# A change to a kernel

A Trainium2 kernel in Tile. Each change is traced through the code before it is run; then its result is given, and at the end why.

## The inputs

From the reference program:

~~~python
D_MODEL = 1024
BATCH = 1
SEQ = 1024
DEPTH = 1
RET_HEADS = 4
RET_DK = 256
RET_DV = 512
RET_CHUNK = 128
RET_QK_W = RET_HEADS * RET_DK
RET_V_W = RET_HEADS * RET_DV
ATT_GROUPS = ((128, 1), (512, 4), (2048, 16))
N_ATT_GROUPS = len(ATT_GROUPS)
ATT_HEADS_PER_GROUP = 4
ATT_HEAD_DIM = 128
ATT_GROUP_W = ATT_HEADS_PER_GROUP * ATT_HEAD_DIM
N_ATT_HEADS = N_ATT_GROUPS * ATT_HEADS_PER_GROUP
REL_BUCKETS = 32
REL_MAX_DIST = 2048
D_FF = 4 * D_MODEL
N_BRANCHES = 2
RMS_EPS = 1e-6
GN_EPS = 1e-5
ROPE_BASE = 10000.0
IN_SIZES = ([RET_QK_W, RET_QK_W, RET_V_W, RET_V_W]
            + [ATT_GROUP_W] * (3 * N_ATT_GROUPS)
            + [D_MODEL] * N_BRANCHES)
IN_COLS = sum(IN_SIZES)
IN_OFFSETS = [sum(IN_SIZES[:i + 1]) for i in range(len(IN_SIZES) - 1)]
kernel_name = "hybrid_retention_dilated_attn_block"
_drawn_inputs = setup_inputs
def setup_inputs(seed: int = 0) -> dict:
    key = jax.random.key(seed)
    ks = jax.random.split(key, 18)
    nrm = jax.random.normal
    f32 = jnp.float32
    return {
        "x": nrm(ks[0], (BATCH, SEQ, D_MODEL), f32),
        "c": nrm(ks[1], (BATCH, D_MODEL), f32),
        "w_ada": nrm(ks[2], (DEPTH, D_MODEL, 6 * D_MODEL), f32) * D_MODEL ** -0.5,
        "b_ada": nrm(ks[3], (DEPTH, 6 * D_MODEL), f32) * 0.02,
        "norm1_g": 1.0 + 0.02 * nrm(ks[4], (DEPTH, D_MODEL), f32),
        "w_in": nrm(ks[5], (DEPTH, D_MODEL, IN_COLS), f32) * D_MODEL ** -0.5,
        "rel_bias": nrm(ks[6], (REL_BUCKETS, N_ATT_HEADS), f32) * 0.5,
        "ret_gn_g": 1.0 + 0.02 * nrm(ks[7], (DEPTH, RET_V_W), f32),
        "ret_gn_b": 0.02 * nrm(ks[8], (DEPTH, RET_V_W), f32),
        "w_ret_out": nrm(ks[9], (DEPTH, RET_V_W, D_MODEL), f32) * RET_V_W ** -0.5,
        "w_att_out": nrm(ks[10], (DEPTH, ATT_GROUP_W, D_MODEL), f32) * ATT_GROUP_W ** -0.5,
        "w_o": nrm(ks[11], (DEPTH, D_MODEL, D_MODEL), f32) * D_MODEL ** -0.5,
        "norm2_g": 1.0 + 0.02 * nrm(ks[12], (DEPTH, D_MODEL), f32),
        "w_ff1": nrm(ks[13], (DEPTH, D_MODEL, D_FF), f32) * D_MODEL ** -0.5,
        "w_ff2": nrm(ks[14], (DEPTH, D_FF, D_MODEL), f32) * D_FF ** -0.5,
        "norm_f_g": 1.0 + 0.02 * nrm(ks[15], (D_MODEL,), f32),
    }
def setup_inputs(seed=0):
    import zlib
    import numpy as np
    out = dict(_drawn_inputs(seed))
    spreads = {}
    factors = {'norm1_g': 5.291,
     'ret_gn_g': 21.418,
     'ret_gn_b': 21.525,
     'norm2_g': 13.749,
     'norm_f_g': 21.063,
     'rel_bias': 14.762}
    for name, (base, spread) in spreads.items():
        noise = np.random.default_rng([zlib.crc32(name.encode()), seed]).standard_normal(out[name].shape)
        drawn = base * np.exp(spread * noise) if base else spread * noise
        out[name] = __import__('jax').numpy.asarray(drawn.astype(out[name].dtype))
    for name, factor in factors.items():
        out[name] = (out[name] * factor).astype(out[name].dtype)
    return out
~~~

## The kernel

This version passes the check below. Parts that the changes do not touch are left out, as marked.

~~~python
import itertools
import math
from contextlib import ExitStack
import numpy as np
import concourse.bass as bass
import concourse.tile as tile
from concourse import mybir
from concourse._compat import with_exitstack
F32 = mybir.dt.float32
F32R = mybir.dt.float32r
AF = mybir.ActivationFunctionType
ALU = mybir.AluOpType
AX = mybir.AxisListType
P = 128
D = 1024
S = 1024
NK = D // P
H = 4
C = 128
NC = S // C
# ... lines 21 to 61 left out
                raw = self.pool.tile([P, 1024], F32, tag="raw", name=f"raw{i}")
# ... lines 63 to 106 left out
def block_kernel(ctx, tc, io, stop=None, dbg=None):
# ... lines 108 to 113 left out
    wraw = ctx.enter_context(tc.tile_pool(name="wraw", bufs=3))
    whl = ctx.enter_context(tc.tile_pool(name="whl", bufs=3))
    PS = {}
    def banks(single):
# ... lines 118 to 121 left out
        PS["p"] = PS["ctx"].enter_context(tc.tile_pool(name=f"psum{PS['i']}", bufs=2, space=bass.MemoryType.PSUM,
                                                       reuse_waits="tile"))
        PS["n"] = 8 if single else 4
        PS["mm"], PS["first"] = 2, {}
    banks(True)
    def ps_mm(name):
        return PS["first"].pop("mm", None) or PS["p"].tile([P, 2, 512], F32, tag="mm", bufs=PS["mm"], name=name)
    def ps_s(name, shape=(P, 512)):
        return PS["first"].pop("s", None) or PS["p"].tile(list(shape), F32, tag="s", bufs=PS["n"], name=name)
    def ps_ac(name, j):
        tag = f"ac{j % 4}"
        return PS["first"].pop(tag, None) or PS["p"].tile([P, 512], F32, tag=tag, bufs=1, name=name)
    def banks_pv(order):
        banks(False)
        PS["n"], PS["mm"] = 2, 1
        for t in order:
            PS["first"][t] = ps_mm("mmf") if t == "mm" else ps_s("sf") if t == "s" else ps_ac(t + "f", int(t[2]))
    def banks_sc():
        banks(False)
        PS["first"]["s"] = ps_s("sf")
# ... lines 142 to 144 left out
    a1 = cst.tile([P, NK], F32, name="a1")
    a2 = cst.tile([P, NK], F32, name="a2")
    dsh = cst.tile([P, NK // 2], F32, name="dsh")
    pad = cst.tile([P, 2 * NK], F32, name="ng2")
    ng2 = pad[:, :NK]
# ... lines 150 to 163 left out
    def mm3(outs, w, xs, first, last, skip=False):
        wh, wl = w
        for o, (xh, xl) in zip(outs, xs):
            nc.tensor.matmul(o, wl, xh, start=first, stop=False, skip_group_check=skip)
# ... lines 168 to 176 left out
    class Blocks:
# ... lines 178 to 202 left out
        def flush(self):
            if self.low:
                _, _, t, src = self.low
                self.low = None
                nc.vector.tensor_sub(t[:, 512:], src, fv(t[:, :512]))
        def mm(self, q, n, ms=range(4)):
            if self.low and self.low[:2] == (q, n):
                self.flush()
            bank = BANK[n]
            ps = self.ps.setdefault(q, [None] * 4)
            if ps[bank] is None:
                ps[bank] = ps_s(f"{self.name}p{q}{bank}")
            t, kind = self.w[q, n]
            for m in ms:
                mm3([ps[bank]], (t[:, m * P:m * P + P], t[:, 512 + m * P:512 + m * P + P]), [self.x[OPERAND[n], m]],
                    m == 0 and n not in ("12", "s4", "22"), m == 3, True)
            if ms[-1] == 3 and self.kept(kind):
                self.slots.append(kind)
        def post(self, q, n):
            a, d, b, c = self.ps[q]
            if n == "11":
                self.t[q] = self.temps(f"{self.name}t{q}")
                nc.scalar.copy(self.t[q][0], a)
                return
            u, v = self.t[q]
            if n == "s1":
                nc.scalar.copy(v, d)
                self.held.add(q)
            elif n == "s2" and q in self.held:
                nc.vector.tensor_sub(u, u, b)
                nc.vector.tensor_add(v, v, u)
                self.out(q, "22", c, v)
            elif n == "s2":
                nc.vector.tensor_sub(u, u, b)
                nc.vector.tensor_sub(v, c, u)
                self.out(q, "22", v, d)
            elif n == "12":
                self.out(q, "11", a)
            elif n == "22":
                self.out(q, "21", c, u)
            elif n == "s4":
                self.out(q, "12", u, d)
        def run(self, items, sums, before=lambda q, n: None, after=lambda q, n: None, ahead=(), lazy=False):
            items_ahead = lambda i: i + 1 < len(items) and items[i + 1][1] in ahead
            for i, (q, n) in enumerate(items):
                before(q, n)
                self.mm(q, n)
                if n in ahead:
                    self.post(q, n)
                while sums and len(self.slots) > 1:
                    self.prep(sums.pop(0))
                if not items_ahead(i) and not (lazy and sums):
                    self.flush()
                if n not in ahead and n != "s1":
                    self.post(q, n)
                after(q, n)
    r0 = ExitStack()
    right0 = r0.enter_context(tc.tile_pool(name="right0", bufs=1, side="right"))
    cb = right0.tile([P, 1024], F32, name="cb")
    hpool_ctx = ExitStack()
    hpool = hpool_ctx.enter_context(tc.tile_pool(name="hpool", bufs=1))
    hh = [hpool.tile([P, S], F32R, name=f"hh{k}") for k in range(NK)]
    hl = [hpool.tile([P, S], F32R, name=f"hl{k}") for k in range(NK)]
    def halves(h, l):
        return [(h[:, :512], l[:, :512]), (h[:, 512:], l[:, 512:])]
    hx = [halves(hh[k], hl[k]) for k in range(NK)]
    decay = right0.tile([P, H * C], F32, name="decay")
    cs = right0.tile([P, 2, S], F32, name="cossin")
    x_ctx = ExitStack()
    xpool = x_ctx.enter_context(tc.tile_pool(name="xpool", bufs=1, reuse_waits="tile"))
    def x4(name, dt=F32):
        return xpool.tile([P, 1024], dt, tag="x", bufs=26, name=name)
    xt = [x4(f"xt{k}") for k in range(NK)]
    rb1 = x4("rb1")
    onehot = [x4("onehot0"), x4("onehot1")]
    rows = [x4("rows"), onehot[1][:, 384:]]
    brow_d = [dram.tile([12, 384], F32, name=f"browd{g}") for g in range(3)]
    bias_d = [[dram.tile([P, 384], F32, name=f"biasd{g}_{a}") for a in range(4)] for g in range(3)]
    early = {}
    def early_load(k):
# ... lines 283 to 289 stand in the diff
        for b in range(nb):
            nc.tensor.matmul(ss[:, b:b + 1], acc[:, b * P:(b + 1) * P], ones, start=True, stop=True)
        if meanwhile:
            meanwhile()
        return rstd_of(ss[:, :nb], name, pool)
    def rstd_of(ss, name, pool):
        nb = ss.shape[1]
        rs = pool.tile([P, 8], F32, tag="rs", bufs=2, name=name + "rs")
        nc.vector.tensor_scalar(rs[:, :nb], ss, 1.0 / D, RMS_EPS, op0=ALU.mult, op1=ALU.add)
        nc.gpsimd.tensor_tensor(rs[:, :nb], rs[:, :nb], mhalf[:, :nb], op=ALU.pow)
        return rs
    def rstd_bcast(rs, b0, nb, name):
        rb = ps_s(name + "rb")
        for b in range(nb):
            nc.tensor.matmul(rb[:, b * P:(b + 1) * P], rs[:, b0 + b:b0 + b + 1].to_broadcast([P, P]),
                             ident, start=True, stop=True)
        return rb[:, :nb * P]
# ... lines 307 to 313 stand in the diff
    def startup(issue, prepare, limits):
        limits = iter(limits)
        first["release"] = lambda: issue(next(limits))
        crow, orow = x4("crow")[:1], x4("orow")[:1, :P]
# ... lines 318 to 331 stand in the diff
            early_load(k)
            if k in (0, 1, 3):
                issue((k + 3) // 2)
# ... lines 335 to 350 stand in the diff
        mod1(1, (SC1,))
        h1_low(0)
        first["lows"].pop(0)()
        mod1(1, (SH1,))
    def bias_rows(g):
        ps = ps_s(f"pb{g}")[:12, :384]
        nc.tensor.matmul(ps, rel[:33], bias_cut(onehot, g)[:33], start=True, stop=True)
        r = bias_cut(rows, g)[:12]
        nc.scalar.copy(r, ps)
    def bias_out(g):
        for a in range(4):
            src = brow_d[g][4 * g + a:4 * g + a + 1]
            nc.sync.dma_start(bias_d[g][a], src.to_broadcast([P, 384]))
    def mod1(k, parts=(SC1, SH1)):
        for i in parts:
            i += k
            t = early[i]
            nc.vector.scalar_tensor_tensor(t, t, 1.0, cb, op0=ALU.mult, op1=ALU.mult, accum_out=mods[:, i:i + 1])
    def mod_prep(i):
        def prep(raw):
            nc.vector.scalar_tensor_tensor(raw, raw, 1.0, cb, op0=ALU.mult, op1=ALU.mult,
                                           accum_out=mods[:, i:i + 1])
            nc.vector.tensor_add(mods[:, i:i + 1], mods[:, i:i + 1], vec[:, VC_BADA + i:VC_BADA + i + 1])
        return prep
    def mod_load(i):
        return io["w_ada"][i], mod_prep(i)
    def h1_mods(k):
        sh = mods[:, SH1 + k:SH1 + k + 1]
        nc.vector.tensor_add(sh, sh, vec[:, VC_BADA + SH1 + k:VC_BADA + SH1 + k + 1])
        nc.vector.scalar_tensor_tensor(a1[:, k:k + 1], mods[:, SC1 + k:SC1 + k + 1], bs1[:, k:k + 1],
                                       vec[:, VC_N1 + k:VC_N1 + k + 1], op0=ALU.add, op1=ALU.mult)
    def h1_scale(k, j=None):
        ts = slice(0, S) if j is None else slice(512 * j, 512 * j + 512)
        t = xt[k][:, ts]
        nc.vector.scalar_tensor_tensor(t, t, a1[:, k:k + 1], rb1 if j is None else first["rb"][j],
                                       op0=ALU.mult, op1=ALU.mult)
        nc.scalar.activation(hh[k][:, ts], t, AF.Identity, bias=mods[:, SH1 + k:SH1 + k + 1])
    def h1_low(k):
        nc.vector.scalar_tensor_tensor(hl[k], xt[k], mods[:, SH1 + k:SH1 + k + 1], fv(hh[k]),
                                       op0=ALU.add, op1=ALU.subtract)
    def proj_mm(ps, w, ks=range(NK), order=range(NK)):
        outs = ps if isinstance(ps, list) else [ps[:, 0, :], ps[:, 1, :]]
        for i in ks:
            mm3(outs, wk(w, order[i]), hx[order[i]], i == 0, i == NK - 1)
    def proj_gen(ps, w):
        for k in range(NK):
            proj_mm(ps, w, [k])
            yield
    def at(gen, n, call):
        for i, _ in enumerate(gen):
            if i == n:
                call()
            yield
    def drain(gen):
        for _ in gen:
            pass
    def weave(main, n, fill, m, lag=0, rest=True):
        done = 0
        for i, _ in enumerate(main):
            while i >= lag and done * (n - lag) < (i + 1 - lag) * m:
                next(fill, None)
                done += 1
        if rest:
            drain(fill)
    ret_ctx = ExitStack()
    R = {}
    def open_ret():
        x_ctx.close()
        R["p"] = ret_ctx.enter_context(tc.tile_pool(name="ret", bufs=1, reuse_waits="tile"))
        R["j"] = j_tile(2)
        for n in R_SMALL:
            R[n] = r_small(n, "00")
        R["state"] = R["p"].tile([P, 2, DV], F32, name="state")
        R["sh"] = R["p"].tile([P, 2, DV], F32R, name="stateh")
        R["sl"] = R["p"].tile([P, 2, DV], F32R, name="statel")
    R_SMALL = {"sm": ([P, C], F32, 1), "kh": ([P, 2, P], F32R, 1), "kl": ([P, 2, P], F32R, 1), "smh": ([P, C], F32R, 2),
               "sml": ([P, C], F32R, 2)}
    def r_small(n, name):
        if n in R:
            return R.pop(n)
        shape, dt, bufs = R_SMALL[n]
# ... lines 432 to 445 left out
    def copy_block():
        if copies:
            d, src, n, j = copies.pop(0)
            nc.sync.dma_start(d[n][j], io[src][WB[n], j])
            if n == "s3":
                quarter_sums(d, io[src], j)
# ... lines 452 to 474 left out
    NG = H * NC
    qk_d = [dram.tile([P, 4, S], F32, name=f"qkd{h}") for h in range(H)]
    v_d = [dram.tile([P, NC, 2, DV], F32, name=f"vd{h}") for h in range(H)]
    def fetch_qk(i):
        h, c = divmod(i, NC)
# ... lines 480 to 487 left out
    def fetch_v(i):
        h, c = divmod(i, NC)
# ... lines 490 to 508 left out
    def s_kt(i):
        p = R["p"]
        g = i
        h, c = divmod(g, NC)
        t = hd["j", g]
        ps = ps_s(f"sT{h}{c}")
# ... lines 515 to 519 left out
        pk = ps_s(f"kT{h}{c}", (P, 2, P)) if c < NC - 1 else None
# ... lines 521 to 524 left out
    def s_halves(g):
        h, c = divmod(g, NC)
# ... lines 527 to 542 left out
    def on_T(h, c):
        po = ps_s(f"oT{h}{c}", (P, 4, P))
        on = hd["o", h, c]
        if c == 0:
            hd["on", h] = [etile(f"on{h}{e}") for e in range(4)]
# ... lines 548 to 566 left out
    def norm_bias(g):
        h, c = divmod(g, NC)
# ... lines 569 to 572 left out
    def normed(g):
        h, c = divmod(g, NC)
        po, _, gr = hd["o", h, c]
        nb = hd.pop("nb")
        on = R["p"].tile([P, DV], F32, tag="on", bufs=2, name=f"onm{h}{c}")
        nc.scalar.activation(on, po, AF.Identity, scale=gr, bias=nb)
        hd["o", h, c] = on
    def silu(h, e):
        hd["srg", h, e] = etile(f"srg{h}{e}")
        nc.scalar.activation(hd["srg", h, e], flat(hd["rgp"]), AF.Silu)
    def chunk(h, c, ahead, w=None):
        p = R["p"]
        g = NC * h + c
# ... lines 586 to 589 left out
        if g == 2:
            first["release"]()
        if c == 7 and h in (1, 2):
            hd["sums"] = result_sums(slice(2 * h - 2, 2 * h))
# ... lines 594 to 621 left out
        if c < NC - 1:
# ... lines 623 to 629 left out
        elif c < NC - 1:
# ... lines 631 to 638 left out
        po = ps_s(f"o{h}{c}")
# ... lines 640 to 644 left out
        if c < NC - 1:
# ... lines 646 to 652 left out
        if g > 1:
            on_T(*divmod(g - 2, NC))
# ... lines 655 to 666 left out
        if c < NC - 1:
# ... lines 668 to 679 left out
    va_d = [dram.tile([S, 512], F32, name=f"vad{g}") for g in range(3)]
    aq_d = {(p, g, a): dram.tile([P, S], F32, name=f"aqd{p}{g}{a}") for p in range(2) for g in range(3) for a in range(2)}
    h12_d = [dram.tile([P, 2, 512], F32, name=f"h12d{m}") for m in range(4)]
    av = {}
    def av_k(g, k, w):
        ws = slice((k % 2) * 512, (k % 2) * 512 + 512)
        if k == 0:
            av[g] = [ps_s(f"av{g}{c}") for c in range(NC)]
# ... lines 688 to 693 left out
        for group in groups:
            for c in range(NC):
                for x, j in group:
                    nc.tensor.matmul(av[g][c], x[k][:, c * C:(c + 1) * C], w[j][:, ws], start=k == 0 and (x, j) == parts[0],
                                     stop=k == NK - 1 and (x, j) == parts[2], skip_group_check=True)
        for c in range(NC) if k == NK - 1 else ():
            if c % 2 == 0:
                t = x4(f"avo{g}{c}")
# ... lines 702 to 704 left out
    def split_first(raw):
# ... lines 706 to 708 left out
        first["lows"].append(lambda: nc.vector.tensor_sub(lo, raw, fv(hi)))
        return hi, lo
    split_first.weight = True
    def av_first(kk):
        def body(ahead, w):
            for k in (2 * kk, 2 * kk + 1):
                if k == 0:
                    for j, rb in enumerate(first["rb"]):
                        nc.scalar.copy(rb1[:, 512 * j:512 * j + 512], rb)
                if k % 2 == 0:
                    ahead(1)
                if k + 1 < NK:
                    h1_mods(k + 1)
                    h1_scale(k + 1)
                    if first["lows"]:
                        first["lows"].pop(0)()
                        h1_low(k + 1)
                        if k + 2 < NK:
                            mod1(k + 2)
                    elif k + 2 < NK:
# ... lines 729 to 736 left out
                if k == 3:
                    first["release"]()
# ... lines 739 to 750 left out
                if k == NK - 1:
# ... lines 752 to 754 left out
                    sh = mods[:, SH1:SH1 + NK].rearrange("p (m j) -> p m j", j=2)
# ... lines 756 to 763 left out
    def sums_of_h(name):
        low = None
        for m in range(4):
            k = 2 * m + 1
            e, o = xt[2 * m], xt[k]
# ... lines 769 to 782 left out
            if name != "t4":
                t = x4(f"xa{name}{m}", F32R)
# ... lines 785 to 792 left out
    ABW = io["w_av"]
    def avb_tile(n, part, name):
        if n in (2, 4, 6) or n > 11:
            return x4(name, F32R)
        return whl.tile([P, 1024], F32R, tag="w" + part, name=name)
    def avb_load(m):
        AB["w", m] = x4(f"abr{m}")
# ... lines 800 to 813 left out
    def avb_fetch(i, j):
        n = ABSEQ[i]
        raw = AB["w", i, j] = cs[:, j] if n == "s3" else x4(f"abr{n}{j}")
# ... lines 817 to 822 left out
        if j is not None and ABSEQ[m] in ("s1", "s2", "s4"):
# ... lines 824 to 827 left out
        nc.scalar.activation(hi, raw, AF.Copy, scale=sign)
# ... lines 829 to 833 left out
        if j is not None and ABSEQ[m] in ("s1", "s2"):
            avb_sum(j, {"s1": "s2", "s2": "s4"}[ABSEQ[m]])
    def avb_mm(i, m):
# ... lines 837 to 844 left out
        for p in range(4):
            if m == 0 and i > 0:
                avb_post(i - 1, p)
            if new and m == 0:
                AB["ps", bank, p] = ps_s(f"av{bank}{p}")
            xh, xl = (z[:, p * P:p * P + P] for z in XA[x, m])
            mm3([AB["ps", bank, p]], (xh, xl), [(wh, wl)], new and m == 0, m == 3, True)
    def avb_post(i, p):
        n = ABSEQ[i]
        ps = AB["ps", VPLAN[n][2], p]
        if n == "11":
            AB["r", p] = x4(f"abr{p}")
# ... lines 857 to 874 left out
    def av_blocks(ahead):
        def tables():
            nc.sync.dma_start(cs, io["cossin"])
            nc.sync.dma_start(decay, io["decay"])
# ... lines 879 to 909 left out
    def a_load(q, part):
        pair = PAIRS[q]
        src = io[{"g": "w_gate2", "a": "w_aq", "s": "w_rg2"}.get(pair[0]) or f"w_r{pair[1]}"]
        i = 2 * pair[1] + pair[2] if pair[0] == "a" else pair[-1]
        if q == 0 or q % 2 == 0 and part == 2:
            r = x4(f"wa{q}{part}")
        else:
            r = wraw.tile([P, 1024], F32, tag="raw", name=f"wa{q}{part}")
        nc.sync.dma_start(r, src[2 * i + part - 1])
        BA.raw[q, part] = r
    def a_place(kind, name):
        return x4(name, F32R) if kind == "x" else whl.tile([P, 1024], F32R, tag=kind, name=name)
    def a_two(name):
        t = x4(name)
# ... lines 924 to 927 left out
    def a_out(q, n, x, y=None):
        pair = PAIRS[q]
        if q not in OA:
            OA[q] = [x4(f"qa{q}{i}") for i in range(2)]
# ... lines 932 to 939 left out
        f = {"g": AF.Sigmoid, "s": AF.Silu}.get(pair[0], AF.Copy)
# ... lines 941 to 956 left out
    def rotate(q):
        _, t, h = PAIRS[q]
        u, v = BA.t[q]
        for hf in range(2):
            hs = slice(512 * hf, 512 * hf + 512)
# ... lines 962 to 969 left out
    srg_d = [[dram.tile([P, S], F32, name=f"srgd{h}{i}") for i in range(2)] for h in range(H)]
    gate_d = [dram.tile([P, S], F32, name=f"gated{i}") for i in range(16)]
    BA = Blocks("qa", XA, ["x"] * 4 + ["wh", "wl"] * 3, lambda kind: True, a_place, a_two, a_temps, a_out)
    def queries_keys(ahead):
# ... lines 974 to 979 left out
        def before(q, n):
            if n == ORDER[0] and q + 2 < NA:
                for part in (1, 2):
                    a_load(q + 2, part)
# ... lines 984 to 1015 left out
    def v_place(i, part, j):
        name = f"vw{part}{i}{j}"
        return whl.tile([P, 1024], F32R, tag="w" + part, name=name) if i % 3 == 1 and i < 13 else x4(name, F32R)
# ... lines 1019 to 1034 left out
    def v_mm(i, p):
# ... lines 1036 to 1038 left out
        if new:
            V["ps", bank, p] = ps_s(f"v{bank}{hp}{p}")
# ... lines 1041 to 1044 left out
    def v_post(i, p):
        hp, n = VSEQ[i]
        ps = V["ps", VPLAN[n][2], p]
        if n == "11":
            V["r", p] = x4(f"vr{hp}{p}", F32R)
# ... lines 1050 to 1057 left out
        if n != "s4" and i > len(VSEQ) - 4:
            t = x4(f"vo{i}{p}", F32R).rearrange("p (a b) -> p a b", a=2)
        elif n != "s4":
            t = wraw.tile([P, 2, DV], F32R, tag="raw", name=f"vo{i}{p}")
# ... lines 1062 to 1071 left out
    later_mods = [G1 + k for k in range(NK)] + [SH2 + k for k in range(NK)] + \
                 [SC2 + k for k in range(NK)] + [G2 + k for k in range(NK)]
    def later_mod(b, j):
        t = cs[:, b]
        nc.vector.scalar_tensor_tensor(t, t, 1.0, cb, op0=ALU.mult, op1=ALU.mult, accum_out=mods[:, j:j + 1])
        nc.vector.tensor_add(mods[:, j:j + 1], mods[:, j:j + 1], vec[:, VC_BADA + j:VC_BADA + j + 1])
    MODS = {"next": 0}
    def mod_fetch(i):
        if i < len(later_mods):
            nc.sync.dma_start(cs[:, i % 2], io["w_ada"][later_mods[i]])
# ... lines 1082 to 1086 left out
    def values(ahead):
        last = len(VSEQ) - 1
        for i, (hp, n) in enumerate(VSEQ):
            if i + 2 <= last:
                v_load(i + 2)
            for p in range(4):
# ... lines 1093 to 1108 left out
                if i == last - 2 and p == 3:
                    first["release"]()
# ... lines 1111 to 1125 left out
    for kk in range(4):
        steps.add(av_first(kk), [(io["w_av"][kk], split_first)], manual=True)
# ... lines 1128 to 1130 left out
    r_loads = {(0, 0): [io["w_rg"][0]], (H - 1, 7): [io["w_ak"][4]]}
    for t in range(1, 2 * H):
        r_loads[(t // 2, 2) if t % 2 else (t // 2 - 1, 7)] = [io["w_rg"][t]]
    for h in range(H):
        for c in range(NC):
# ... lines 1136 to 1139 left out
    A = {"later": []}
# ... lines 1141 to 1157 left out
    def tok(g, blk):
        return slice(128 * blk, 128 * blk + 128)
    def keys(g, blk):
        if g == 0 and blk > 0 or g == 1 and blk % 2 == 1:
            return slice(128 * (blk - 1), 128 * (blk + 1))
# ... lines 1163 to 1216 left out
    def scores_gen(pair, g, a):
# ... lines 1218 to 1221 left out
        for bank in SB[g]:
            ps = ps_s(f"sc{pair}{g}{a}{bank[0]}")
# ... lines 1224 to 1250 left out
    def scores_end(pair, g, a):
# ... lines 1252 to 1264 left out
        for blk in range(8):
            v = pslice(g, t, blk)[0]
            nc.scalar.activation(v, v, AF.Exp, bias=ng[:, blk:blk + 1], accum_out=st[:, g, blk, 2 + a:3 + a])
# ... lines 1268 to 1276 left out
    def v_fetch(pair, g):
        for j in range(2):
            if g == 0:
                A["v", g, j] = [A["r1"].tile([P, S], F32R, tag="att", bufs=8, name=f"vl{pair}{g}{j}")]
# ... lines 1281 to 1284 left out
    def vs_high(pair, g, j):
        if g == 0:
            hi = A["r1"].tile([P, S], F32R, tag="att", bufs=8, name=f"vh{pair}{g}{j}")
# ... lines 1288 to 1311 left out
    def stats_out(pair, g):
        if g == 1:
            A["stn"] = A["p"].tile([P, 3, 8, 4], F32, tag="stn", name=f"stn{pair}")
        d = dram.tile([S, 4], F32, name=f"std{pair}{g}")
# ... lines 1316 to 1320 left out
    def weights(pair):
# ... lines 1322 to 1343 left out
        ds = [dram.tile([S, 2], F32, name=f"wtd{pair}{g}") for g in (1, 2)]
# ... lines 1345 to 1363 left out
    def pv_tr(pair, g, a, bank):
        p, t = A["p"], A["P", g, a]
        pt = ps_s(f"pt{pair}{g}{a}{bank[0]}")
# ... lines 1367 to 1374 left out
    def pv_mm(pair, g, a, bank, pt, accs):
# ... lines 1376 to 1382 left out
        for i, q, k, n in runs:
            cs = slice(i * 128, (i + n) * 128)
            hf = q // 4
            first = hf not in accs
            if first:
# ... lines 1388 to 1390 left out
            nc.tensor.matmul(o, v[1], ph[:, cs], start=first, stop=False, skip_group_check=True)
            nc.tensor.matmul(o, v[0], pl[:, cs], start=False, stop=False, skip_group_check=True)
            nc.tensor.matmul(o, v[0], ph[:, cs], start=False, stop=True, skip_group_check=True)
    def pv_end(pair, g, a, acc, hf):
        sumt = A["P", 0, a][:, :1024]
        if g == 0:
            nc.scalar.copy(sumt[:, 512 * hf:512 * hf + 512], acc)
        else:
            n = 2 * g
            sv = sumt.rearrange("p (i r) -> p r i", r=2 * n)[:, n * hf:n * hf + n]
            nc.vector.tensor_add(sv, acc.rearrange("p (r i) -> p r i", r=n), sv)
        if g == 2 and hf == 1:
            h = 2 * pair + a
            ah = A["r1"].tile([P, S], F32R, tag="att", bufs=8, name=f"ah{h}")
            al = A["r1"].tile([P, S], F32R, tag="att", bufs=8, name=f"al{h}")
# ... lines 1406 to 1430 left out
    def weave_pv(main, n, pair, parts, ahead, last=None):
        first = A.get(("at", pair), 0)
        if first == 0:
# ... lines 1434 to 1437 left out
        A["at", pair] = first + parts
        lead = 2 if first == 0 else 1
        done = 0
        for y in range(parts):
# ... lines 1442 to 1445 left out
            for call in calls.get(first + y, ()):
                call()
        drain(main)
        if first + parts == NPV:
# ... lines 1450 to 1466 left out
    def att_step(pair, i):
        g, a = combos[i]
        def body(*args):
# ... lines 1470 to 1473 left out
            if i > 0:
                last = combos[i - 1]
                weave(gen, NK, scores_gen(pair, *last), len(SB[last[0]]), lag=2)
            elif pair == 0:
# ... lines 1478 to 1480 left out
                on_T(H - 1, NC - 2)
                on_T(H - 1, NC - 1)
                drain(gen)
                u_final(H - 1)
                for add in result_sums(slice(4, 8)):
# ... lines 1486 to 1488 left out
            else:
                weave_pv(gen, NK, 0, 10, args[0], lambda: k_split(pair, g, a, ps))
# ... lines 1491 to 1503 left out
    def cover_step(pair, n):
        i = COVER[pair][n]
        def body(*args):
# ... lines 1507 to 1529 left out
            else:
                weave_pv(gen, NK, pair, 20 if pair else (16, 14)[n - 2], args[0])
                t = A["r1"].tile([P, S], F32, tag="att", bufs=8, name=f"g0{i}s")
# ... lines 1533 to 1535 left out
    for pair in range(2):
        for i, (g, a) in enumerate(combos):
            steps.add(att_step(pair, i),
                      ([] if i == pair == 0 else [wsplit(io["w_ak"][g * 4 + 2 * pair + a])]) +
                      ([(aq_d[pair, *combos[i - 1]], q_prep(pair, *combos[i - 1]))] if i > 0 else []),
                      manual=i == 0)
        for n in range(len(COVER[pair])):
            more = [(aq_d[pair, *combos[-1]], q_prep(pair, *combos[-1]))] if n == 0 else []
            steps.add(cover_step(pair, n), more + [wsplit(io["w_gate"][len(COVER[0]) * pair + n])], manual=n > 0)
# ... lines 1545 to 1547 left out
    def gate_step(ahead, w):
        ps = ps_mm("gate9")
        weave_pv(proj_gen(ps, w), NK, 1, 20, ahead)
# ... lines 1551 to 1553 left out
        t = G["p"].tile([P, S], F32, tag="g1", bufs=8, name="g11")
# ... lines 1555 to 1559 left out
    def gate_load(b, j):
        G[b, j] = G["p"].tile([P, S], F32, tag=f"g{b}", bufs=8, name=f"g{b}{j}")
        nc.sync.dma_start(G[b, j], gate_d[8 * b + j])
    steps.add(gate_step, [wsplit(io["w_gate"][len(COVER[0] + COVER[1])])], manual=True)
    def open_mh():
        hpool_ctx.close()
        G["mh"] = mh_ctx.enter_context(tc.tile_pool(name="mh", bufs=1, reuse_waits="tile"))
        nc.vector.scalar_tensor_tensor(a2, mods[:, SC2:SC2 + NK], 1.0, vec[:, VC_N2:VC_N2 + NK],
                                       op0=ALU.add, op1=ALU.mult)
        G["mp"] = mh_ctx.enter_context(tc.tile_pool(name="mp", bufs=1, reuse_waits="tile"))
        sh = mods[:, SH2:SH2 + NK].rearrange("p (m j) -> p m j", j=2)
# ... lines 1571 to 1638 left out
    def r_place(i, part, s):
        name = f"rw{part}{i}{s}"
        if i == 0:
            return G["p"].tile([P, 1024], F32R, tag="g0", bufs=8, name=name)
        if i % 3 == 1:
            return whl.tile([P, 1024], F32R, tag="w" + part, name=name)
# ... lines 1645 to 1650 left out
    def r_mm(i, p):
# ... lines 1652 to 1654 left out
        if new and bank != "c":
            Q["ps", bank, p] = ps_s(f"ro{bank}{p}")
        hi, lo = Q["w", i, p // 2]
        for m in range(4):
            k = slice(512 * (p % 2) + m * P, 512 * (p % 2) + m * P + P)
            mm3([Q["ps", bank, p]], (hi[:, k], lo[:, k]), [Q["x", i, m]], new and m == 0, m == 3, True)
    def r_post(n, p):
        ps = Q["ps", RPLAN[n][2], p]
        if n == "11":
            Q["r", 2 * p] = G["p"].tile([P, S], F32, tag="g0", bufs=8, name=f"ret{2 * p}")
        if n == "s1":
            Q["r", 2 * p + 1] = G["p"].tile([P, S], F32, tag="g0", bufs=8, name=f"ret{2 * p + 1}")
# ... lines 1667 to 1683 left out
    def r_final(blk, p):
        i, hf = 2 * p + int(blk[0]) - 1, int(blk[1]) - 1
        hs = slice(512 * hf, 512 * hf + 512)
# ... lines 1687 to 1694 left out
    def r_split(blk, p):
        i, hf = 2 * p + int(blk[0]) - 1, int(blk[1]) - 1
        m = G[1, i][:, 512 * hf:512 * hf + 512]
        if blk == "21":
            t = A["r1"].tile([P, S], F32R, tag="att", bufs=8, name=f"m{i}{hf}")
# ... lines 1700 to 1706 left out
    def ret_out(ahead):
        banks(True)
        for p in range(4):
            Q["ps", "c", p] = ps_s(f"roc{p}")
# ... lines 1711 to 1746 left out
    for j in range(4):
        steps.add(att_out_step(j), [wsplit(io["w_att_out"][j])])
    steps.add(ret_out, manual=True)
    def x1_load(f, src=None):
        t = G["p"].tile([P, S], F32, tag="g0", bufs=8, name=f"x1{'r' if src else ''}_{f}")
        nc.sync.dma_start(t, (src or io["xT"])[f])
        G["x1", f] = t
    def norm_acc(x, f, key, pool):
        n = x.shape[1]
        if f == 0:
            acc = pool.tile([P, 512], F32, tag="nacc", bufs=2, name=f"acc{key}")[:, :n]
            nc.scalar.activation(acc, x, AF.Square)
            G["acc", key] = acc
        else:
            sq = pool.tile([P, 512], F32, tag="nsq", bufs=2, name=f"sq{key}{f}")[:, :n]
            nc.scalar.activation(sq, x, AF.Square)
            (nc.vector if f == 7 else nc.gpsimd).tensor_add(G["acc", key], G["acc", key], sq)
    def wo_step(hf, f):
        def body(w):
# ... lines 1766 to 1774 left out
            hs = slice(512 * hf, 512 * hf + 512)
            ps = ps_s(f"wo{hf}{f}")
# ... lines 1777 to 1779 left out
            if hf == 1 and f == 0:
                G["rs"] = rstd_rows(G["acc", "n20"], "n20", G["mp"])
            if hf == 1 and f == 1:
                G["rb"] = rstd_bcast(G["rs"], 0, 4, "n20")
# ... lines 1784 to 1790 left out
    x1_d = [dram.tile([P, S], F32, name=f"x1d{f}") for f in range(8)]
# ... lines 1792 to 1795 left out
    def h2_first(ks):
# ... lines 1797 to 1799 left out
        for k in ks:
            t = G["x1", k][:, :512]
            nc.vector.scalar_tensor_tensor(t, t, a2[:, k:k + 1], G["rb"], op0=ALU.mult, op1=ALU.mult)
# ... lines 1803 to 1808 left out
        if ks[-1] == NK - 1:
            low()
    for hf in range(2):
        for f in range(8):
            steps.add(wo_step(hf, f), [wsplit(io["w_o"][f])])
# ... lines 1814 to 1817 left out
    a_d = {t: dram.tile([P, S], F32, name=f"ad{t}") for t in range(8 * NS, 2 * NQ)}
    xs_d = [dram.tile([P, 7, 4, 512], F32, name=f"xsd{c}") for c in range(NS)]
    def w1_load(q, part):
        if q < 2:
            t = G["p"].tile([P, 1024], F32, tag="g1", bufs=8, name=f"w1r{q}{part}")
        elif q < 3:
            t = wraw.tile([P, 1024], F32, tag="raw", name=f"w1r{q}{part}")
        else:
            t = G["p"].tile([P, 1024], F32, tag="g0", bufs=8, name=f"w1r{q}{part}")
        nc.sync.dma_start(t, io["w_ff1"][2 * q + part - 1])
        BF.raw[q, part] = t
# ... lines 1829 to 1839 left out
    def f_out(q, n, x, y=None):
        if ("out", q) not in M:
            M["out", q] = [G["p"].tile([P, S], F32, tag="g0", bufs=8, name=f"a{2 * q + i}") for i in range(2)]
# ... lines 1843 to 1849 left out
        nc.scalar.activation(o, o, AF.Square)
# ... lines 1851 to 1859 left out
    def a_sums(q, part):
        e, o = M["out", q]
        r = A["r1"].tile([P, 2, 512], F32, tag="att", bufs=8, name=f"as{q}{part}")
        if part == 0:
# ... lines 1864 to 1871 left out
        nc.sync.dma_start(xs_d[c][:, 3 + 2 * part:5 + 2 * part, m], r)
    BF = Blocks("f", X, ["g1"] * 4 + ["att*"] * 4 + ["att"] * 2 + ["att*"] * 2 + ["wh", "wl"] * 3,
                lambda kind: kind in ("att", "wh", "wl"), f_place, f_sums, f_temps, f_out)
    def x_split(name, m, src, pool, tag, bufs, k=None):
# ... lines 1876 to 1887 left out
    def ff1(ahead):
        def t_(k, half):
            return G["x1", k][:, 512 * half:512 * half + 512]
        def norm(k):
            t = t_(k, 1)
            nc.vector.scalar_tensor_tensor(t, t, a2[:, k:k + 1], G["rb"], op0=ALU.mult, op1=ALU.mult)
        BF.mm(0, "11", range(3))
        G["rs"] = rstd_rows(G["acc", "n21"], "n21", G["mp"], lambda: BF.prep((2, "11"), (2, "s1")))
# ... lines 1896 to 1898 left out
        G["rb"] = rstd_bcast(G["rs"], 0, 4, "n21")
# ... lines 1900 to 1964 left out
        for k in range(NK):
            del G["x1", k]
        for part in (1, 2):
            w1_load(3, part)
        sums = [(q, n) for q in range(2, NQ) for n in ORDER]
        items = sums[:4] + [(0, "22"), (1, "22")] + sums[4:]
        def before(q, n):
            if (q, n) == (2, "22"):
                for part in (1, 2):
                    w1_load(4, part)
            if q > 2 and n == ORDER[0] and q + 2 < NQ:
                for part in (1, 2):
                    w1_load(q + 2, part)
# ... lines 1978 to 1980 left out
        late = {(q + 1, n): (q, part) for q in range(Q0, Q0 + 4 * NS) for part, n in enumerate(("11", "s1"))}
# ... lines 1982 to 2001 left out
    def b_tiles(name):
        return (G["p"].tile([P, S], F32R, tag="g1", bufs=8, name=name + "h"),
                A["r1"].tile([P, S], F32R, tag="att", bufs=8, name=name + "l"))
    def b_raw(c, b, s):
# ... lines 2006 to 2008 left out
        nc.sync.dma_start(t, io["w_ff2s"][(4 * c + ("11", "12", "21", "22").index(b)) * 2 + s])
# ... lines 2010 to 2018 left out
    def b_load(i):
        for j in range(2):
# ... lines 2021 to 2025 left out
            lo = A["r1"].tile([P, S], F32R, tag="att", bufs=8, name=f"b{i}{j}l")
            nc.sync.dma_start(fv(lo), src)
            B["x", i, j] = lo
    def b_x(i, j):
        lo = B["x", i, j]
        hi = G["p"].tile([P, S], F32R, tag="g1", bufs=8, name=f"b{i}{j}h")
# ... lines 2032 to 2053 left out
    def b_mm(i, p):
        c, n = SEQ[i]
        bank = PLAN[n][1]
        if n in ("11", "s1", "12"):
            B["ps", bank, p] = ps_s(f"f2{bank}{i}{p}")
# ... lines 2059 to 2068 left out
    def second_ahead(n):
        if n == "11":
            nc.vector.tensor_scalar_mul(ng2, mods[:, G2:G2 + NK], -1.0)
# ... lines 2072 to 2090 left out
    def ff2_blocks(ahead):
        for i, (c, n) in enumerate(SEQ):
# ... lines 2093 to 2101 left out
            if i == len(SEQ) - 2:
                first["release"]()
# ... lines 2104 to 2124 left out
    def ff2(c, j):
        def body(w):
            xs = [halves(*M["a", 4 * c + k]) for k in range(4)]
            for f in range(2):
                i = 2 * j + f
                ps = [ps_s(f"f2{c}{i}{hf}") for hf in range(2)]
# ... lines 2131 to 2146 left out
    def ff2_last(r, j):
        t0, n = RUNS[r]
        hs = slice(t0, t0 + n)
        def body():
            for i in (2 * j, 2 * j + 1):
                ps = ps_s(f"f2l{r}{i}")[:, :n]
# ... lines 2153 to 2175 left out
    def fin_rows(r):
        G["rs", r] = rstd_rows(G["acc", f"nf{r}"], f"nf{r}", G["mp"])
    def fin_bcast(r):
        G["rb", r] = rstd_bcast(G["rs", r], 0, RUNS[r][1] // P, f"nf{r}")
    def fin_out(r, tiles):
        t0, n = RUNS[r]
        hs = slice(t0, t0 + n)
        for i in tiles:
# ... lines 2184 to 2186 left out
            nc.vector.scalar_tensor_tensor(o[:, i % 2, :], G["x1", i][:, hs], vec[:, VC_NF + i:VC_NF + i + 1],
                                           G["rb", r], op0=ALU.mult, op1=ALU.mult)
            if i % 2 == 1:
                nc.sync.dma_start(io["out"][i - 1:i + 1].rearrange("f p t -> p f t")[:, :, hs], o)
# ... lines 2191 to 2201 left out
    for c in range(2 * NS, 7):
        for j in range(4):
            steps.add(ff2(c, j), [wsplit(io["w_ff2"][4 * (c - 2 * NS) + j])] + behind)
            behind = [(a_d[4 * c + 4 + j], a_prep(4 * c + 4 + j))]
    for r in range(3):
        for j in range(4):
            steps.add(ff2_last(r, j), behind + [(io["w_ff2"][28 - 8 * NS + j], last_prep(j))] if r == 0 else [])
            behind = []
    steps.run(startup)
    mh_ctx.close()
    gate_ctx.close()
    right_ctx.close()
    PS["ctx"].close()
def _cols(w):
    k, n = w.shape
    return np.ascontiguousarray(w.reshape(k // P, P, n // P, P).transpose(2, 1, 0, 3)).reshape(n // P, P, -1)
def _pairs(w):
    k, n = w.shape
    t = w.reshape(k // 256, 2, P, n // 256, 2, P).transpose(3, 4, 2, 1, 0, 5)
    return np.ascontiguousarray(t).reshape(n // P, P, -1)
def _k4(w):
    k = w.shape[0]
    t = w.reshape(k // 512, 4, P, 4, 2, P).transpose(0, 3, 2, 4, 1, 5)
    return np.ascontiguousarray(t).reshape(k // 512 * 4, P, 1024)
def _quads(w):
    k = w.shape[0]
    t = w.reshape(k // 1024, 4, 2, P, 2, 2, 2, P).transpose(0, 6, 2, 4, 3, 5, 1, 7)
    return np.ascontiguousarray(t).reshape(-1, P, 1024)
def _blocks(w):
    t = _quads(w).reshape(2, 4, 2, P, 1024).transpose(1, 3, 0, 2, 4)
    return np.ascontiguousarray(t.reshape(4, P, 4, 1024).transpose(0, 2, 1, 3))
def _vblocks(w):
    t = w.reshape(4, 2, P, 2, 2, 512).transpose(4, 1, 2, 3, 0, 5)
    return np.ascontiguousarray(t.reshape(4, P, 4, 1024).transpose(0, 2, 1, 3))
def _vcols(w, width):
    n = w.shape[1] // width
    kk = 1024 // width
    t = w.reshape(NK // kk, kk, P, n, width).transpose(3, 0, 2, 1, 4)
    return np.ascontiguousarray(t).reshape(n * (NK // kk), P, 1024)
def _vec(v):
    return np.asarray(v).reshape(-1, P).T
def _constants():
    f = np.float32
    half = 128
    inv = (f(10000.0) ** (-np.arange(half, dtype=f) / f(half))).astype(f)
    ang = inv[:, None] * np.arange(S, dtype=f)[None, :]
    cossin = np.stack([np.cos(ang), np.sin(ang)], axis=1).astype(f)
    cst = np.zeros((P, CS_W), f)
    decay = np.zeros((P, H * C), f)
    cst[:, CS_ID:CS_ID + P] = np.eye(P, dtype=f)
    i = np.arange(C, dtype=np.float64)
    for h in range(H):
        lg = math.log(GAMMA[h])
        decay[:, h * C:(h + 1) * C] = \
            np.where(i[None, :] >= i[:, None], np.exp(-lg * (i[:, None] + 1)), 0.0) / 16.0
        cst[:, CS_KDEC + h] = np.exp(lg * (C - 1 - i)) / 16.0
        cst[:, CS_EPS + h] = GN_EPS * np.exp(-2 * lg * (i + 1))
    cst[:, CS_ONE] = 1.0
    cst[:, CS_MH:CS_MH + 8] = -0.5
    def bucket(d):
        large = 16 + (np.log(np.maximum(d, 1).astype(f) / f(16)) / f(math.log(2048 / 16)) * f(16)).astype(np.int32)
        return np.where(d < 16, d, np.minimum(large, 31))
    onehot = np.zeros((33, 3, 384), f)
    y = np.arange(384)
    m = 255 - y
    for g, (win, dil) in enumerate(GROUPS):
        if g < 2:
            ok, dist = (m >= 0) & (m <= 128), np.clip(m, 0, 128) * dil
        else:
            ok, dist = (m >= 0) & (m <= 127) & (m % 2 == 0), np.clip(m, 0, 127) // 2 * dil
        onehot[bucket(dist), g, y] = 1.0
        onehot[32, g, ~ok] = NEG
    return {"cossin": cossin, "cst": cst, "decay": decay, "onehot": onehot.reshape(33, -1)}
def pack(x, c, w_ada, b_ada, norm1_g, w_in, rel_bias, ret_gn_g, ret_gn_b,
         w_ret_out, w_att_out, w_o, norm2_g, w_ff1, w_ff2, norm_f_g):
    A = np.asarray
    w = A(w_in)[0]
    att = w[:, 6144:10752].reshape(1024, 3, 3, 512)
    rg = w[:, 4096:6144].reshape(1024, 4, 512)
    gates = lambda js: np.concatenate([w[:, 10752 + P * j:10752 + P * j + P] for j in js], axis=1)
# ... lines 2282 to 2288 stand in the diff
             _vec(A(ret_gn_g)[0]), _vec(A(ret_gn_b)[0])], axis=1)),
        "rel_bias": A(rel_bias),
        "w_rq": _pairs(w[:, 0:1024]),
        "w_rk": _pairs(w[:, 1024:2048]),
        "w_rv": _vblocks(w[:, 2048:4096]),
        "w_rg": _cols(rg[:, :, :256].reshape(1024, 1024)),
        "w_rg2": _pairs(rg[:, :, 256:].reshape(1024, 1024)),
        "w_aq": _pairs(att[:, :, 0].reshape(1024, 1536)),
        "w_ak": _cols(att[:, :, 1].reshape(1024, 1536)),
        "w_av": _vcols(att[:, :, 2].reshape(1024, 1536), 512),
        "w_gate": _cols(gates(i for c in COVER for i in c)),
        "w_gate2": _pairs(gates(GATES)),
        "w_ret_out": _blocks(A(w_ret_out)[0]),
        "w_att_out": _k4(A(w_att_out)[0]),
        "w_o": _cols(A(w_o)[0]),
        "w_ff1": _pairs(A(w_ff1)[0]),
        "w_ff2": _k4(np.concatenate([A(w_ff2)[0, :512], A(w_ff2)[0, 3584:]])),
        "w_ff2s": _quads(A(w_ff2)[0, 512:3584]),
    }
    a.update(_constants())
    return a
def kernel(**inputs):
    import concourse.bacc as _bacc
    from concourse.bass_utils import run_bass_kernel_spmd as _run
    packed = pack(**inputs)
    nc = _bacc.Bacc("TRN2", target_bir_lowering=False, num_devices=1, dynamic_dma_scratch_size=1024)
    arrays, io = {}, {}
    for name, a in packed.items():
        arrays[f"in_{name}_dram"] = a
        io[name] = nc.dram_tensor(f"in_{name}_dram", a.shape, mybir.dt.from_np(a.dtype), kind="ExternalInput").ap()
    io["out"] = nc.dram_tensor("out_0_dram", (NK, P, S), F32, kind="ExternalOutput").ap()
    with tile.TileContext(nc) as tc:
        block_kernel(tc, io)
    r = _run(nc, [arrays], core_ids=[0])
    out = r.results[0]["out_0_dram"].reshape(D, S)
    return np.ascontiguousarray(out.T).reshape(1, S, D)
~~~

## The check

Each version is built for the chip and then run in the instruction-level simulator with its race detector on. The run must end, and the outputs must be finite and agree with the reference within bounds. A version can fail by a data race, a semaphore race, a deadlock, NaN or inf, wrong values, a read of memory that it has not written, or a refusal by the build. The simulator fills memory that was never written with NaN and refuses most reads of bytes that still belong to an earlier tile. Tile gives a tile its slot at its first write; tiles of one tag take their slots in the order in which the code first writes them, while other ready work may be reordered; a deadlock over slots is found when the kernel is built. The race detector takes semaphore waits and drains, with what follows from them, as order. Queue order serves between TensorE's matmuls and transposes, except in the row-tile case below; on another engine it does not order a compute instruction's write after an earlier compute instruction's read, whatever the distance. It also counts as data races, when nothing orders them, two engines on one PSUM bank and 32-partition quadrant, reads included; two matmuls from different row tiles of one tiling mode into one bank and quadrant; and two Pool instructions in which different Q7 cores both read or both write the same 16 partitions, the cores being counted from each operand's start partition. A wait on an engine's compute instruction covers its earlier compute instructions. Most reads of SBUF or PSUM bytes last written under another tensor's name are refused, padding included.

## Change 1, to the kernel above

~~~diff
--- before.py
+++ after.py
@@ -283,7 +283,6 @@
         for i in (SC1 + k, SH1 + k):
             early[i] = x4(f"em{i}")
             nc.sync.dma_start(early[i], io["w_ada"][i])
-        nc.sync.dma_start(xt[k], io["xT"][k])
     def rstd_rows(acc, name, pool, meanwhile=None):
         nb = acc.shape[1] // P
         ss = ps_s(name + "ss")
@@ -307,7 +306,6 @@
     bs1 = xpool.tile([P, NK], F32, name="bs1")
     rel = xpool.tile([P, 12], F32, name="rel")
     dsh1 = xpool.tile([P, NK // 2], F32, name="dsh1")
-    ss1 = xpool.tile([P, NK], F32, name="ss1")
     first = {"lows": []}
     def bias_cut(t, g):
         return t[0][:, 384 * g:384 * g + 384] if g < 2 else t[1][:, :384]
@@ -318,14 +316,14 @@
         nc.vector.memset(rel[32:33], 1.0)
         nc.vector.memset(orow, 1.0)
         nc.sync.dma_start(crow, io["c"])
-        xn = [x4(f"xn{b}") for b in range(NC)]
-        for b in range(NC):
-            nc.sync.dma_start(xn[b], io["x"][b])
-            if b == 1:
+        acc, sqs = x4("acc1"), [x4("sq0"), x4("sq1")]
+        for k in range(NK):
+            nc.sync.dma_start(xt[k], io["xT"][k])
+            if k == 4:
                 nc.sync.dma_start(rel[:32], io["rel_bias"])
                 for g in range(3):
                     nc.sync.dma_start(bias_cut(onehot, g)[:33], io["onehot"][:, 384 * g:384 * g + 384])
-            if b == 4:
+            if k == 6:
                 nc.sync.dma_start(ct, io["cst"])
                 nc.sync.dma_start(vec, io["vec"])
         for k in range(NK):
@@ -335,16 +333,25 @@
         for j in range(2):
             pc = ps_s(f"pc{j}")
             nc.tensor.matmul(pc, orow, crow[:, j * 512:(j + 1) * 512], start=True, stop=True)
-            nc.scalar.activation(cb[:, j * 512:(j + 1) * 512], pc, AF.Silu)
-        for b in range(NC):
-            nc.scalar.activation(xn[b], xn[b], AF.Square, accum_out=ss1[:, b:b + 1])
-        for g in range(3):
+            first["pc", j] = pc
+        nc.scalar.activation(acc, xt[0], AF.Square)
+        for k in range(1, NK):
+            sq = sqs[k % 2]
+            cut = 512 if k == NK - 1 else S
+            for a in range(0, S, cut):
+                part = slice(a, a + cut)
+                nc.scalar.activation(sq[:, part], xt[k][:, part], AF.Square)
+                nc.vector.tensor_add(acc[:, part], acc[:, part], sq[:, part])
+            if k in (2, 3):
+                nc.scalar.activation(cb[:, (k - 2) * 512:(k - 1) * 512], first["pc", k - 2], AF.Silu)
+        for g in range(2):
             bias_rows(g)
-        rs = rstd_of(ss1, "n1", xpool)
+        rs = [rstd_rows(acc[:, 512 * j:512 * j + 512], f"n1{j}", xpool) for j in range(2)]
+        bias_rows(2)
         mod1(0)
         nc.vector.tensor_scalar_add(bs1, vec[:, VC_BADA + SC1:VC_BADA + SC1 + NK], 1.0)
         h1_mods(0)
-        first["rb"] = [rstd_bcast(rs, 4 * j, 4, f"n1{j}") for j in range(2)]
+        first["rb"] = [rstd_bcast(rs[j], 0, 4, f"n1{j}") for j in range(2)]
         prepare(1)
         for j in range(2):
             h1_scale(0, j)
@@ -2282,7 +2289,6 @@
     a = {
         "xT": np.ascontiguousarray(A(x)[0].T).reshape(NK, P, S),
         "c": A(c).reshape(1, D),
-        "x": A(x)[0].reshape(NC, P, D),
         "w_ada": np.ascontiguousarray(A(w_ada)[0].T).reshape(48, P, D),
         "vec": np.ascontiguousarray(np.concatenate(
             [_vec(A(norm1_g)[0]), _vec(A(norm2_g)[0]), _vec(A(norm_f_g)), _vec(A(b_ada)[0]),
~~~

### Trace

1. The hunks, in order.
- Hunk 1: the DMA into `xt[k]` leaves `early_load`.
- Hunk 2: the tile `ss1` is removed.
- Hunk 3: the eight `xn` tiles go, and `acc1`, `sq0`, `sq1` come in (tag "x", bufs=26). `xt[k]` is loaded here. The `rel`/`onehot` loads move to k == 4, the `ct`/`vec` loads to k == 6.
- Hunk 4: the Silu of `pc0` and `pc1` (PSUM tag "s", 8 slots) is deferred. ScalarE squares `xt[k]` and VectorE sums into `acc`. `rstd_rows` runs twice (two more "s" tiles, two "rs" tiles with bufs=2), `bias_rows(2)` moves behind them, and `rstd_bcast` takes `rs[j], 0, 4`.
- Hunk 5: the input "x" is dropped from `pack`.

2. The values. `io["xT"]` is x transposed and reshaped to (NK, P, S), so `xt[k][p, t]` = x[t, 128k + p].
- k = 0: `acc` = xt0², over all 1024 columns.
- k = 1: `cut` = 1024, one part, `sqs[1]` written whole, `acc` += it.
- k = 4: the same with `sqs[0]`.
- k = 7: `cut` = 512, parts 0:512 and 512:1024, on `sqs[1]`.

After that `acc[p, t]` is the sum over k of x[t, 128k + p]². Is any column of `sq` read unwritten? Each `tensor_add` reads the `part` that the activation above it wrote, so none is.

3. `rstd_rows(acc[:, 512j:512j+512])`: `nb` = 4, and `matmul(ss[:, b:b+1], acc[:, bP:(b+1)P], ones, start=True, stop=True)` contracts the 128 partitions. So `ss[i, b]` is the sum of squares of token 512j + 128b + i over 1024 features, which matches `1.0 / D` in `rstd_of`. The old `ss1[i, b']` held token 128b' + i with b' = 4j + b, the same token.

Do four `start=True` matmuls in one bank harm each other? The Trainium skill, "PSUM — Partial Sum Buffer", states that the first-matmul flag clears the written bits and not the data, and that single matmuls packed into one bank are fine when nothing accumulates. Each of the four overwrites its own column. `rstd_of` reads `ss[:, :nb]` only, columns 0 to 3, all written.

4. `rstd_bcast(rs[j], 0, 4)` reads `rs[:, 0:1]` to `rs[:, 3:4]`. `rstd_of` writes `rs[:, :nb]` with nb = 4, so columns 4 to 7 of the [P, 8] tile are neither written nor read. Two "rs" tiles live at once in `xpool`, and `tag="rs", bufs=2` gives two slots. `rs[0]` is read after `rs[1]` is written, which two slots allow exactly. `mhalf[:, :4]` lies within the eight columns set to -0.5 in `_constants`.

5. Legality of operands. The stationary operand is an F32 SBUF slice [128, 128], the moving one is `ones`; the target `ss[:, b:b+1]` and `cst[:, CS_ONE] = 1.0` make it one column. Its definition is left out. The load of `ct` stands at k == 6 of hunk 3, ahead of these matmuls in the code, so Tile records the write before the read. `tensor_add(acc, acc, sq)` has two SBUF inputs, both from partition 0, the same quadrant. `tensor_scalar` reads one PSUM input. The GpSimd `pow` touches only `rs` and `mhalf`, both SBUF; its two instances write different tiles and both read `mhalf` from the same start partition, so each Q7 core reads its own 16 partitions.

6. Ordering on SBUF. Is `sqs[0]` overwritten at k = 4 while the add of k = 2 still reads it? Both accesses name the same tile, so Tile tracks the write after the read and emits the wait. Chained adds into `acc` are read-after-write on VectorE on one tile, tracked likewise. `h1_scale(0, j)` overwrites `xt[0]` in place on VectorE after ScalarE's Square read it. That is tracked on the tile, and also follows through the data: `first["rb"][j]` depends on `rs[j]`, `acc` and every Square.

The removed in-place Squares on `xn[b]` carried waits for `ss1`, which is gone. Every `xt[k]` is still written once, by the loop `for k in range(NK)` in hunk 3, before its first read.

7. PSUM slots, tag "s", `PS["n"] = 8` from `banks(True)`. First writes in code order: pc0, pc1, pb0, pb1, n10ss, n11ss, pb2, n10rb, n11rb. That is nine tiles for eight slots, against seven before. The ninth needs one release. `pc0` is released by its Silu at k == 2, which depends only on `crow` and `orow`, so a slot is free.

Later `av_k` takes eight tiles `av{g}{c}`. These need both rb tiles freed: the readers are `h1_scale(0, j)` and the copies `nc.scalar.copy(rb1[...], rb)` at k == 0 of `av_first`, none depending on an av matmul. No cycle appears in the printed lines. Each pc, ss and rb tile is its own bank while live; `rb` has a VectorE and a ScalarE reader, which Tile serializes as one tile.

8. `cb` is now written inside the Square loop: k = 2 gives columns 0:512 from `pc0`, k = 3 gives 512:1024 from `pc1`. Its first printed reader is `mod1(0)`, after the loop. `issue((k + 3) // 2)` runs before either version writes `cb`, so its position relative to that write is unchanged.

9. Slots of tag "x", 26. Before: xt 8, rb1, onehot 2, rows, crow, orow, xn 8, em 16 = 38 tiles. After: xn 8 replaced by 3, 33 tiles. Both exceed 26, so early loads wait for releases. Can the waiting close a cycle?

New first-write order: orow 1, crow 2, xt0 to xt4 3–7, onehot0, onehot1 8–9, xt5 to xt7 10–12, then the 16 em tiles 13–28, then acc 29, sq1 30, sq0 31, rows 32, rb1 33. In the old order the em and xt tiles followed xn, whose release needed no further slot.

10. Since tiles of a tag are first written in code order, `acc` comes after all 16 em tiles. Slots 1–26 hold orow, crow, xt 8, onehot 2 and 14 em tiles (k = 0 to 6). The pc matmuls free orow and crow, which admits the two em tiles of k = 7. Now 26 are live: xt 8, onehot 2, em 16. `acc` needs a release.

11. Who can release? `xt` lives far on. `onehot0` is read by the matmuls of `bias_rows(0)` and `(1)`, which need PSUM slots pb0, pb1 (free, third and fourth) and no "x" slot, so it frees one slot: `acc` takes it. `onehot1` is also `rows[1]` (`onehot[1][:, 384:]`), read later for g = 2, so it stays. `mod1(0)` needs `cb`, whose Silus depend only on pc, and `early[SC1]`, `early[SH1]`; ready work may be reordered, so it frees two slots: sq1 and sq0. Live is again 26. `rows` needs a fourth. `mod1(1, (SC1,))` and `mod1(1, (SH1,))` need only `cb` and free two more: rows and rb1. After the adds, sq0, sq1 and acc release three further slots.

The in-place accumulation writes to separate columns of `mods`, so these calls do not wait on `acc`. Whether `prepare` places an "x" tile among these is in left-out lines; `split_first` lines 706 to 708 decide it.

12. Weighing. Values, indices, operands and PSUM slots close. The riskiest point is the first write of `acc`, 29th in a tag of 26 slots. It is met by releases that need no new slot: the pc matmuls, the `bias_rows` matmuls on `onehot0`, and `mod1`, whose line `scalar_tensor_tensor(t, t, 1.0, cb, ...)` is the last use of each em tile. This rests on reordering of ready work; a slot deadlock at build is the possible fault, but the printed lines give a schedule without one. The forecast is a pass.

Verdict before the run: it passes the check (chance of passing: 66 in 100).

### Result

The version deadlocked.

~~~text
DeadlockException: Deadlock detected!
Tile raw3_544 (needed by I-545, InstDMACopy from kernel.py::64) is waiting for a slot of tag 'raw' of pool 'wraw' (bufs=3); all of that tag's slots are held by raw0_294, raw1_300, raw2_310.
Tile sq1_275 (needed by I-333, InstActivation from kernel.py::343) is waiting for a slot of tag 'x' of pool 'xpool' (bufs=26); all of that tag's slots are held by acc1_273, em0_292, em10_302, em11_306, em12_312, em13_316, em14_320, em15_324, em1_298, em2_304, em3_308, em4_314, em5_318, em6_322, em7_326, em8_290, em9_296, onehot1_117, xt0_107, xt1_108, xt2_109, xt3_110, xt4_111, xt5_112, xt6_113, xt7_114.
If the tiles on a line above must be live at the same time, raise bufs= for their tag or give some of them another tag.
  line 2326, in kernel: with tile.TileContext(nc) as tc:
~~~

## Trying a fix

The message's `xpool` line shows 26 of 26 slots held when `sq1` wants one: eight `xt`, sixteen `em`, `onehot1` and `acc1`. `onehot0` has gone, so `acc1` took its place. Step 11 counts on `mod1(0)` to free two `em` tiles. That call needs `cb`, but the change moved the Silus writing `cb` to k == 2 and k == 3, behind the Square that wants `sq1` on ScalarE; `mod1(0)` likewise stands behind the adds on VectorE. The message shows that no such release came. The `raw3` line, with its three holders, is likely a consequence, as the steps behind cannot run. The old in-place Squares of `xn` needed no further slot. A repair must give both square buffers room outside tag "x". The two rows of `cs` lie idle throughout `startup`, and using them keeps the deferred Silus and the load order.

~~~diff
--- before.py
+++ after.py
@@ -317,5 +317,5 @@
         nc.vector.memset(orow, 1.0)
         nc.sync.dma_start(crow, io["c"])
-        acc, sqs = x4("acc1"), [x4("sq0"), x4("sq1")]
+        acc, sqs = x4("acc1"), [cs[:, 0], cs[:, 1]]
         for k in range(NK):
             nc.sync.dma_start(xt[k], io["xT"][k])
~~~

Both square buffers now need no "x" slot, so the loop runs with the 26 held tiles. `rows` then needs one: `acc1` gives it after the `rstd_rows` matmuls, which wait on no copy of `bias_rows` and use the fifth and sixth PSUM slots. `rb1` follows `mod1(0)`, as before the change. `cs` holds 1024 columns per row, and its later loads wait on the same tile. The main risk is the wait of `rows` or a left-out slot user. Chance of passing: 84 in 100.

The patched version passed the check.

The pass bears out that two further slots of tag "x" were what the build lacked. With `sqs` in `cs` the `raw3` wait is gone too, so it was a consequence. The patch cures the fault; it was not run on a chip. It keeps the deferred Silus and the load order. It gives up only the independence of `cs`: its later loads wait for the last reads of the squares. The sentence "A repair must give both square buffers room outside tag "x"" is too strict. An order of the code in which the Silus and `mod1(0)` stand ahead of the Squares that need the buffers would also free two `em` slots in time; that order was not run.

## Why change 1 failed

Tile's rule decides the case together with the code order on each engine: tiles of one tag are first written in code order. The `early_load(k)` loop stands above the Squares, so the `em` tiles take their slots before both square buffers, and those must wait for a release.

Which of the instructions behind the blocked Square stayed in code order, the message does not say. But a left-out line of the kernel enters `tc.manual_schedule()`, under which each engine issues its instructions in the order written, so a release behind the blocked write on its engine does not come.

Before the change, `xn[b]` came ahead of the `em` tiles and was squared in place.

On a chip. The build stops while the instructions are being ordered, so no program exists and nothing reaches a chip.

The trace in hindsight. Steps 9 and 10 counted correctly, and step 11 rightly gave the slot of `onehot0` to `acc`. Step 11 then went wrong on `mod1(0)`: "ready work may be reordered, so it frees two slots: sq1 and sq0". It treated as certain a reordering that this kernel's `tc.manual_schedule()` does not permit. Its two slots from `mod1(1, ...)` rest on the same reordering. Step 12's "the printed lines give a schedule without one" repeats the error, and its riskiest point, the first write of `acc`, was not the one that blocked.

The `bias_rows` matmuls, which freed `onehot0`, had no blocked write ahead of them on TensorE. The Silus and `mod1(0)` did have one on their engines. Walking each engine in code order would have stopped at `sq1`.

Step 8 checked the moved Silu only against its reader, not against its new neighbours on ScalarE. Step 7's "depends only on `crow` and `orow`" has the same gap. Step 11 also lets `acc` go "After the adds", but the matmuls of `rstd_rows` still read it. Its doubt about the left-out `split_first` lines did not bear on this stop, since none of the "x" holders in the message comes from them. The trace named no second fault, and the patched version showed none.

To carry over. When a change adds tiles to a tag whose slots are full, walk each engine in code order and check that the releasing instruction and its producers do not stand, on their own engines, behind the write that waits or behind an instruction that needs its result. Under `tc.manual_schedule()` a slot whose release is written behind the waiting write on the same engine does not come free while that write waits.
